# Encoder layer with SSD branch, attention branch, gated merge and feed-forward

A Trainium2 kernel in Tile, and a series of changes to it. Each change is traced through the code, then its result is given.

The kernel normalises and transposes its input into `hTh` and `hTl`. It then loops over eight SSD groups: `ssd_project` and `conv` make B, C and x, `ssd` forms a group's output, `gated_norm` writes it as `yTh` and `yTl`, and `ssd_branch` adds its projection to `ysacc`. Attention, the gated merge, the output projection and the feed-forward layer follow. Matmuls accumulate in eight PSUM banks divided among the tags of `BANKS`; ScalarE and VectorE evacuate, VectorE and GpSimd combine, and every tile's slot passes on only when all accessors of the tile are done. SBUF pools are stacked from two sides, and the Trainium skill ("SBUF — State Buffer") leaves 224 − 16 = 208 KiB usable per partition.

## The inputs

The reference program's inputs, by name, type and shape:

~~~text
x: float32 [1, 512, 1024]
ln0_g: float32 [1024]
ln0_b: float32 [1024]
w_in: float32 [1, 1024, 11328]
conv_w: float32 [1, 5, 4096]
conv_b: float32 [1, 4096]
a_log: float32 [1, 2, 32]
dt_bias: float32 [1, 2, 32]
d_skip: float32 [1, 32]
ssd_norm_w: float32 [1, 2048]
rpb: float32 [1, 16, 15, 31]
w_attn_br: float32 [1, 1024, 1024]
w_ssd_br: float32 [1, 2048, 1024]
b_gate: float32 [1, 2048]
w_o: float32 [1, 1024, 1024]
ln1_g: float32 [1, 1024]
ln1_b: float32 [1, 1024]
w_ff1: float32 [1, 1024, 4096]
w_ff2: float32 [1, 4096, 1024]
ln2_g: float32 [1, 1024]
ln2_b: float32 [1, 1024]
~~~

## The kernel

This version passes the check below. Parts that the changes do not touch are left out, as marked.

~~~python
from contextlib import ExitStack
import numpy as np
import concourse.bass as bass
import concourse.tile as tile
from concourse import mybir
from concourse._compat import with_exitstack
F32 = mybir.dt.float32
F32R = mybir.dt.float32r
I32 = mybir.dt.int32
AF = mybir.ActivationFunctionType
ALU = mybir.AluOpType
PSUM = bass.MemoryType.PSUM
DRAM = bass.MemoryType.DRAM
P = 128
S = 512
D = 1024
NT = S // P
KD = D // P
D_INNER = 2048
D_FF = 4096
NH = 16
HD = 64
GW = 64
G = 8
HPG = 4
SH = 32
CT = 32
OFF_Q, OFF_K, OFF_V, OFF_Z = 0, 1024, 2048, 3072
OFF_X, OFF_B, OFF_C, OFF_DT, OFF_G = 5120, 7168, 8192, 9216, 9280
ALPHA = 2.0 ** 0.25
EPS = 1e-5
RPB_W = 48
BANKS = {"mm": 2, "tr": 2, "cb": 1, "yd": 1, "so": 2}
PC_CW = 0
PC_CB = PC_CW + CT * 5
PC_BG = PC_CB + CT
PC_NW = PC_BG + 16
# ... lines 38 to 41 left out
PC_N = PC_B1 + KD
CC_ID = 0
CC_TF = 128
CC_TB = 256
CC_MI = 384
CC_M0 = 640
CC_N = 896
@with_exitstack
def encoder_layer(ctx, tc, x, w_in, w_attn_br, w_ssd_br, w_o, w_ff1, w_ff2, pcols, rows64,
                  d_skip, ln_rows, rpb_pad, consts, lmask, out, dbg=None):
    nc = tc.nc
    def dump(name, ap):
        if dbg is not None and name in dbg:
            nc.sync.dma_start(dbg[name], ap)
    cp = ctx.enter_context(tc.tile_pool(name="cp", bufs=1))
    wp = ctx.enter_context(tc.tile_pool(name="wp", bufs=2))
    dp = ctx.enter_context(tc.tile_pool(name="dp", bufs=1, space=DRAM))
    psx = ctx.enter_context(tc.tile_pool(name="psx", bufs=1, space=PSUM))
    def split_weights(parts, nk, ncol, name, hi, lo, eng=nc.vector, pool=None, after=None):
        st = (pool or wp).tile([P, nk, ncol], F32, tag="ws", name=f"ws_{name}")
# ... lines 62 to 75 left out
    def weights(parts, nk, ncol, name, eng=nc.vector, pool=None, after=None):
        hi = (pool or wp).tile([P, nk, ncol], F32R, tag="wh", name=f"wh_{name}")
        lo = (pool or wp).tile([P, nk, ncol], F32R, tag="wl", name=f"wl_{name}")
        return split_weights(parts, nk, ncol, name, hi, lo, eng, pool, after)
    def mm3(o, lh, ll, rh, rl, start, stop):
        nc.tensor.matmul(o, lh, rh, start=start, stop=False)
        nc.tensor.matmul(o, ll, rh, start=False, stop=False)
        nc.tensor.matmul(o, lh, rl, start=False, stop=stop)
    def rsqrt(pool, v, n, name, keep=None):
        vh = pool.tile([P, n], F32, tag="rs_v", bufs=2, name=f"rs_v_{name}")
        nc.vector.tensor_scalar(out=vh, in0=v, scalar1=EPS, scalar2=None, op0=ALU.add)
        vn = pool.tile([P, n], F32, tag="rs_n", bufs=2, name=f"rs_n_{name}")
        nc.vector.tensor_scalar(out=vn, in0=vh, scalar1=-0.5, scalar2=None, op0=ALU.mult)
        y = pool.tile([P, n], F32, tag="rs_y", bufs=2, name=f"rs_y_{name}") if keep is None else keep
        nc.vector.tensor_scalar(out=y.bitcast(I32), in0=vh.bitcast(I32), scalar1=-0.5,
                                scalar2=float(0x5F3759DF), op0=ALU.mult, op1=ALU.add)
        t = pool.tile([P, n], F32, tag="rs_t", bufs=2, name=f"rs_t_{name}")
# ... lines 93 to 102 left out
    def layer_norm_core(pool, src, dst, name, keep=None):
        st = pool.tile([P, 2, 6], F32, tag="ln_st", bufs=2, name=f"ln_st_{name}")
        for j in range(2):
            nc.vector.bn_stats(st[:, j, :], src[:, j * 512 : (j + 1) * 512])
        mv, y = keep or (pool.tile([P, 2], F32, tag="ln_mv", bufs=2, name=f"ln_mv_{name}"), None)
        nc.vector.bn_aggr(mv, st)
        r = rsqrt(pool, mv[:, 1:2], 1, name, y)
        nc.vector.tensor_scalar(out=dst, in0=src, scalar1=mv[:, 0:1], scalar2=r, op0=ALU.subtract,
                                op1=ALU.mult)
    hpool = tc.tile_pool(name="hT", bufs=1, reuse_waits="tile")
    xpool = hpool.__enter__()
    hTh = xpool.tile([P, KD, S], F32R, name="hTh")
    hTl = xpool.tile([P, KD, S], F32R, name="hTl")
    ysacc = xpool.tile([P, KD, S], F32, name="ysacc")
    gc = tc.tile_pool(name="gc", bufs=1, reuse_waits="tile")
    gcp = gc.__enter__()
    pa = tc.tile_pool(name="pa", bufs=1, reuse_waits="tile")
    pap = pa.__enter__()
    xts = []
    cst = cp.tile([P, CC_N], F32, name="cst")
    pc = cp.tile([P, PC_N], F32, name="pc")
    for t in range(NT):
        xt = pap.tile([P, D], F32, name=f"xt{t}")
# ... lines 126 to 133 left out
    ones = gcp.tile([P, P], F32, name="ones")
    nc.vector.memset(ones, 1.0)
    eps = cp.tile([P, 1], F32, name="eps")
    nc.vector.memset(eps, EPS)
    warm = cp.tile([P, 1], F32, name="warm")
    nc.scalar.activation(warm, eps, AF.Sqrt)
    def to_channels(xn, t0, nt, gcol, bcol, dsth, dstl, pool, name):
        for k in range(KD):
            tp = psx.tile([P, nt, P], F32, tag="tr", bufs=BANKS["tr"], name=f"tp_{name}_{k}")
            for t in range(nt):
                nc.tensor.transpose(tp[:, t, :], xn[t][:, k * P : (k + 1) * P], ident)
            v = pool.tile([P, nt * P], F32, tag="tc_v", bufs=2, name=f"tc_{name}_{k}")
            nc.scalar.activation(v, tp, AF.Identity, bias=pc[:, bcol + k : bcol + k + 1],
                                 scale=pc[:, gcol + k : gcol + k + 1])
            sl = slice(t0 * P, (t0 + nt) * P)
            nc.vector.tensor_copy(dsth[:, k, sl], v)
            nc.vector.tensor_tensor(out=dstl[:, k, sl], in0=v, in1=dsth[:, k, sl].bitcast(F32),
                                    op=ALU.subtract)
    last = {}
    def in_turn(f, *args, **kw):
        e = f.__self__
        with tc.issue_after(last[e]) if e in last else ExitStack():
            last[e] = f(*args, **kw).ins
    v_, a_ = nc.vector, nc.scalar
    sts = [pap.tile([P, 2, 6], F32, name=f"ln0_st{t}") for t in range(NT)]
    mv = cp.tile([P, NT, 2], F32, name="ln0_mv")
    rs = cp.tile([P, NT, 2], F32, name="ln0_rs")
    ln0 = [(mv[:, t, 0:1], rs[:, t, 0:1]) for t in range(NT)]
    xns = [pap.tile([P, D], F32, name=f"xn{t}") for t in range(NT)]
    dtps = psx.tile([P, S], F32, tag="cb", bufs=BANKS["cb"], name="ps_dt")
    wdt = weights([(w_in, 0, OFF_DT, 64)], KD, 64, "dt", nc.gpsimd, pap)
    banks = (("so", "so", "yd", "tr"), ("tr", "mm", "mm", "so"))
    for t2 in range(2):
# ... lines 167 to 173 left out
        vh = pap.tile([P, 2], F32, name=f"ln0_v{t2}")
        in_turn(a_.activation, vh, mv[:, pr, 1], AF.Sqrt, bias=eps)
        nv = pap.tile([P, 2], F32, name=f"ln0_n{t2}")
# ... lines 177 to 195 left out
        tps = [psx.tile([P, 2, 2, P], F32, tag=b, bufs=BANKS[b], name=f"tp_h0_{t2}_{i}")
# ... lines 197 to 205 left out
        for half, tpx in enumerate((tps0, tps)):
            sl = slice(half * 256, (half + 1) * 256)
            for k in range(KD):
                v = pap.tile([P, 2 * P], F32, tag="tc_v", bufs=6, name=f"tc_h0_{half}_{k}")
# ... lines 210 to 222 left out
    def project(ps, w, col, width=P):
        wh, wl = w
        for k in range(KD):
            mm3(ps, wh[:, k, col : col + width], wl[:, k, col : col + width], hTh[:, k, :],
                hTl[:, k, :], k == 0, k == KD - 1)
    def group_weights(g, after=None, eng=None):
        wb = weights([(w_in, 0, OFF_B + g * P, P), (w_in, 0, OFF_C + g * P, P)], KD, 256, f"bc{g}",
                     nc.gpsimd if eng is None else eng, after=after)
        wx = weights([(w_in, 0, OFF_X + g * 256, 256)], KD, 256, f"x{g}", nc.gpsimd)
        return wb, wx
    w0 = group_weights(0, after, (nc.gpsimd, nc.vector))
    nc.sync.dma_start(cst[:, P:CC_N], consts[:, P:CC_N])
    r64 = gcp.tile([P, 2, 64], F32, name="r64")
    nc.sync.dma_start(r64, rows64.partition_broadcast(P))
    msk = gcp.tile([P, HPG, P], I32, name="msk")
    nc.sync.dma_start(msk, lmask)
    dsk = gcp.tile([P, SH], F32, name="dsk")
    nc.sync.dma_start(dsk, d_skip.partition_broadcast(P))
    pa.__exit__(None, None, None)
    sm = tc.tile_pool(name="sm", bufs=1, side="right", reuse_waits="tile")
    smp = sm.__enter__()
    dtT = smp.tile([64, S], F32, tag="tT", name="dtT")
    nc.scalar.activation(dtT, dtps[:64], AF.Copy)
    tp = psx.tile([P, NT, 64], F32, tag="tr", bufs=BANKS["tr"], name="tp_dt")
    for c in range(NT):
        nc.tensor.transpose(tp[:, c, :], dtT[:, c * P : (c + 1) * P], ident[:64, :64])
    def s64(name):
        return smp.tile([P, NT, 64], F32, name=name)
# ... lines 251 to 272 left out
    dt = gcp.tile([P, NT, 64], F32, name="dt")
    nc.vector.scalar_tensor_tensor(out=dt.rearrange(f2), in0=xb.rearrange(f2), scalar=0.0,
                                   in1=pp.rearrange(f2), op0=ALU.max, op1=ALU.add)
    ea = smp.tile([P, 64], F32, name="ea")
# ... lines 277 to 291 left out
    pcs = psx.tile([P, 2, NT, 64], F32, tag="cb", bufs=BANKS["cb"], name="pcs")
# ... lines 293 to 297 left out
    acsT = smp.tile([64, S], F32, tag="tT", name="acsT")
    for d, tri in ((0, tri_f), (1, tri_b)):
        pt = psx.tile([P, S], F32, tag="so", bufs=BANKS["so"], name=f"ps_acsT{d}")
# ... lines 301 to 304 left out
    acs_d = dp.tile([G, NT, 2, HPG, P], F32, name="acs_d")
# ... lines 306 to 308 left out
    amd = gcp.tile([P, NT, 64], F32, name="amd")
    nc.vector.tensor_tensor(out=amd, in0=acs_ps, in1=ln, op=ALU.subtract)
    eacs = gcp.tile([P, NT, 64], F32, name="eacs")
    nc.scalar.activation(eacs, acs_ps, AF.Exp)
    dec = gcp.tile([P, NT, 64], F32, name="dec")
    nc.scalar.activation(dec, tot_ps, AF.Exp)
    wst = gcp.tile([P, NT, 64], F32, name="wst")
    nc.vector.tensor_tensor(out=wst, in0=tot_ps, in1=amd, op=ALU.subtract)
    nc.scalar.activation(wst, wst, AF.Exp)
    sb = tc.tile_pool(name="sb", bufs=1, reuse_waits="tile")
    sbp = sb.__enter__()
    dump("dt", dt)
    dump("eacs", eacs)
    def by_dir(t, c, g):
        return t[:, c, :].rearrange("p (d h) -> p d h", d=2)[:, :, g * HPG : (g + 1) * HPG]
    def conv(ps, ct, name):
        acc = sbp.tile([P, S], F32, tag="cv", bufs=6, name=f"cv_{name}")
        def tap(j):
            return pc[:, PC_CW + ct * 5 + j : PC_CW + ct * 5 + j + 1]
        nc.scalar.activation(acc, ps, AF.Identity, bias=pc[:, PC_CB + ct : PC_CB + ct + 1],
                             scale=tap(2))
        for j in (0, 1, 3, 4):
            d = j - 2
            o = slice(max(0, -d), S - max(0, d))
            i = slice(max(0, d), S - max(0, -d))
            nc.vector.scalar_tensor_tensor(out=acc[:, o], in0=ps[:, i], scalar=tap(j),
                                           in1=acc[:, o], op0=ALU.mult, op1=ALU.add)
        nc.scalar.activation(acc, acc, AF.Silu)
        return acc
    def ssd_project(g, wb, wx):
        res = []
        for i, (w, col, ct) in enumerate(((wb, 0, 16 + g), (wb, P, 24 + g), (wx, 0, 2 * g),
                                          (wx, P, 2 * g + 1))):
            ps = psx.tile([P, S], F32, tag="mm", bufs=BANKS["mm"], name=f"ps_x{g}_{i}")
            project(ps, w, col)
            res.append(conv(ps, ct, f"{g}_{i}"))
        return res
    def z_project(g):
        wz = weights([(w_in, 0, OFF_Z + g * 256, 256)], KD, 256, f"z{g}", nc.gpsimd)
        sz = sbp.tile([P, NT, 256], F32, tag="sz", name=f"sz{g}")
        for c2 in range(2):
            ps = psx.tile([P, 2, 256], F32, tag="mm", bufs=BANKS["mm"], name=f"ps_z{g}_{c2}")
            for j in range(2):
                c = 2 * c2 + j
                for k in range(KD):
                    mm3(ps[:, j, :], hTh[:, k, c * P : (c + 1) * P], hTl[:, k, c * P : (c + 1) * P],
                        wz[0][:, k, :], wz[1][:, k, :], k == 0, k == KD - 1)
            nc.scalar.activation(sz[:, 2 * c2 : 2 * c2 + 2, :], ps, AF.Silu)
        return sz
    def ssd(g, bT, cT, x0, x1):
        xT = (x0, x1)
        tp = psx.tile([P, NT, P], F32, tag="tr", bufs=BANKS["tr"], name=f"tp_b{g}")
        for c in range(NT):
            nc.tensor.transpose(tp[:, c, :], bT[:, c * P : (c + 1) * P], ident)
        btok = sbp.tile([P, NT, P], F32, tag="btok", name=f"btok{g}")
        nc.scalar.activation(btok, tp, AF.Copy)
        xtok = sbp.tile([P, NT, 256], F32, tag="xtok", name=f"xtok{g}")
        for c2 in range(2):
            tp = psx.tile([P, 2, 256], F32, tag="tr", bufs=BANKS["tr"], name=f"tp_x{g}_{c2}")
# ... lines 368 to 373 left out
        cb = psx.tile([P, NT, P], F32, tag="cb", bufs=BANKS["cb"], name=f"cb{g}")
# ... lines 375 to 377 left out
        cbd = sbp.tile([P, NT], F32, tag="cbd", name=f"cbd{g}")
        junk = sbp.tile([P, P], F32, tag="junk", name=f"junk{g}")
# ... lines 380 to 382 left out
        coef = sbp.tile([P, NT, HPG], F32, tag="coef", name=f"coef{g}")
# ... lines 384 to 388 left out
        hst = sbp.tile([P, NT, 2, 256], F32, tag="hst", name=f"hst{g}")
        hst8 = hst.rearrange("p c d f -> p (c d) f")
        def of_pairs(t, a, step):
            v = t.rearrange("p c (d h) -> p (c d) h", d=2)[:, :, g * HPG : (g + 1) * HPG]
            return v[:, two(a, step)].unsqueeze(3).to_broadcast([P, 2, HPG, HD])
        def two(a, step):
            e = a + 2 * step
            return slice(a, e if e >= 0 else None, step)
        def weighted(c, ds):
            xw = sbp.tile([P, 2, 256], F32, tag="xw", bufs=2, name=f"xw{g}_{c}")
            x4 = xtok[:, c, :].rearrange("p (h q) -> p h q", h=HPG)
            if len(ds) == 2:
                nc.gpsimd.tensor_tensor(
                    out=xw.rearrange("p d (h q) -> p d h q", h=HPG),
                    in0=x4.unsqueeze(1).to_broadcast([P, 2, HPG, HD]), in1=of_pairs(wst, 2 * c, 1),
                    op=ALU.mult)
            else:
                d = ds[0]
                nc.gpsimd.tensor_tensor(
                    out=xw[:, d, :].rearrange("p (h q) -> p h q", h=HPG), in0=x4,
                    in1=by_dir(wst, c, g)[:, d, :].unsqueeze(2).to_broadcast([P, HPG, HD]),
                    op=ALU.mult)
            return xw
        st = psx.tile([P, 2, 256], F32, tag="so", bufs=BANKS["so"], name=f"st{g}_03")
        for d, c in ((0, 0), (1, 3)):
            xw = weighted(c, (d,))
            nc.tensor.matmul(st[:, d, :], btok[:, c, :], xw[:, d, :], start=True, stop=True)
        nc.scalar.activation(hst8[:, two(2, 3), :], st, AF.Copy)
        xws = {1: weighted(1, (0, 1)), 2: weighted(2, (0, 1))}
        for step, (src, dst) in enumerate((((2, 3), (4, -1)), ((4, -1), (6, -5)))):
            st = psx.tile([P, 2, 256], F32, tag="so", bufs=BANKS["so"], name=f"st{g}_{step}")
            for d in range(2):
                c = (1 + step) if d == 0 else (2 - step)
                nc.tensor.matmul(st[:, d, :], btok[:, c, :], xws[c][:, d, :], start=True, stop=True)
            tmp = sbp.tile([P, 2, 256], F32, tag="htmp", name=f"htmp{g}_{step}")
            nc.gpsimd.tensor_tensor(
                out=tmp.rearrange("p d (h q) -> p d h q", h=HPG),
                in0=hst8[:, two(*src), :].rearrange("p d (h q) -> p d h q", h=HPG),
                in1=of_pairs(dec, *src), op=ALU.mult)
            nc.vector.tensor_tensor(out=hst8[:, two(*dst), :], in0=st, in1=tmp, op=ALU.add)
        y = sbp.tile([P, NT, 256], F32, tag="yz", name=f"yz{g}")
        for c2 in range(2):
            cs = slice(2 * c2, 2 * c2 + 2)
            yd = psx.tile([P, 2, 256], F32, tag="yd", bufs=BANKS["yd"], name=f"yd{g}_{c2}")
            for c in (2 * c2, 2 * c2 + 1):
                bc = sbp.tile([P, 2, HPG, P], F32, tag="bc", bufs=4, name=f"bc{g}_{c}")
                nc.sync.dma_start(bc, acs_d[g, c].partition_broadcast(P))
                for d, eng in ((0, nc.vector), (1, nc.gpsimd)):
                    eng.tensor_tensor(
                        out=bc[:, d], in0=bc[:, d],
                        in1=by_dir(amd, c, g)[:, d, :].unsqueeze(2).to_broadcast([P, HPG, P]),
                        op=ALU.subtract)
                nc.vector.copy_predicated(bc[:, 0], msk, bc[:, 1])
                m = bc[:, 1]
                nc.scalar.activation(m, bc[:, 0], AF.Exp)
                nc.vector.tensor_tensor(out=m, in0=m,
                                        in1=cb[:, c : c + 1, :].to_broadcast([P, HPG, P]),
                                        op=ALU.mult)
                for h in range(HPG):
                    nc.tensor.matmul(yd[:, c % 2, h * HD : (h + 1) * HD], m[:, h, :],
                                     xtok[:, c, h * HD : (h + 1) * HD], start=True, stop=True)
            t2 = sbp.tile([P, 2, 256], F32, tag="t2", bufs=2, name=f"t2_{g}_{c2}")
            nc.gpsimd.tensor_tensor(
                out=t2.rearrange("p c (h q) -> p c h q", h=HPG),
                in0=xtok[:, cs, :].rearrange("p c (h q) -> p c h q", h=HPG),
                in1=coef[:, cs, :].unsqueeze(3).to_broadcast([P, 2, HPG, HD]), op=ALU.mult)
            for c in (2 * c2, 2 * c2 + 1):
                ds = [d for d in range(2) if (c, d) not in ((0, 0), (3, 1))]
                yo = psx.tile([P, 2, 256], F32, tag="so", bufs=BANKS["so"], name=f"yo{g}_{c}")
                d0, d1 = ds[0], ds[-1] + 1
                mm = nc.tensor.matmul(yo[:, d0:d1, :], cT[:, c * P : (c + 1) * P], hst[:, c, d0:d1, :],
                                      start=True, stop=True)
                t1 = sbp.tile([P, 2, 256], F32, tag="t1", bufs=2, name=f"t1_{g}_{c}")
                t14, yo4 = (t[:, d0:d1].rearrange("p d (h q) -> p d h q", h=HPG) for t in (t1, yo))
                if len(ds) == 2:
                    ea4 = of_pairs(eacs, 2 * c, 1)
                else:
                    ea4 = by_dir(eacs, c, g)[:, d0:d1, :].unsqueeze(3).to_broadcast(
                        [P, 1, HPG, HD])
                nc.vector.tensor_tensor(out=t14, in0=yo4, in1=ea4, op=ALU.mult)
                for d in ds:
                    nc.gpsimd.tensor_tensor(out=t2[:, c % 2], in0=t2[:, c % 2], in1=t1[:, d],
                                            op=ALU.add)
            for c in (2 * c2, 2 * c2 + 1):
                nc.vector.tensor_tensor(out=y[:, c, :], in0=yd[:, c % 2], in1=t2[:, c % 2],
                                        op=ALU.add)
        return y, mm.ins
    def gated_norm(g, yz, sz):
        ssq = sbp.tile([P, NT], F32, tag="ssq", name=f"ssq{g}")
        for c in range(NT):
            if c % 2 == 0:
                cs = slice(c, c + 2)
                nc.gpsimd.tensor_tensor(out=yz[:, cs], in0=yz[:, cs], in1=sz[:, cs], op=ALU.mult)
            nc.scalar.activation(sz[:, c, :], yz[:, c, :], AF.Square, accum_out=ssq[:, c : c + 1])
        nc.vector.tensor_scalar(out=ssq, in0=ssq, scalar1=1.0 / 256.0, scalar2=None, op0=ALU.mult)
        r = rsqrt(sbp, ssq, NT, f"rms{g}")
        for c in range(NT):
            nc.vector.tensor_scalar(out=yz[:, c, :], in0=yz[:, c, :], scalar1=r[:, c : c + 1],
                                    scalar2=None, op0=ALU.mult)
        dump(f"yn{g}", yz)
        yTh = sbp.tile([P, 2, S], F32R, tag="yTh", name=f"yTh{g}")
        yTl = sbp.tile([P, 2, S], F32R, tag="yTl", name=f"yTl{g}")
        for i in range(2):
            tp = psx.tile([P, NT, P], F32, tag="tr", bufs=BANKS["tr"], name=f"tp_y{g}_{i}")
            for c in range(NT):
                nc.tensor.transpose(tp[:, c, :], yz[:, c, i * P : (i + 1) * P], ident)
            nw = pc[:, PC_NW + 2 * g + i : PC_NW + 2 * g + i + 1]
            nc.scalar.activation(yTh[:, i, :], tp, AF.Copy, scale=nw)
            nc.vector.scalar_tensor_tensor(out=yTl[:, i, :], in0=tp.rearrange("p c s -> p (c s)"),
                                           scalar=nw, in1=yTh[:, i, :].bitcast(F32), op0=ALU.mult,
                                           op1=ALU.subtract)
        return yTh, yTl
    def ssd_branch(g, yh, yl):
        e = nc.vector if g >= G - 2 else nc.gpsimd
        wh, wl = weights([(w_ssd_br, g * 256, 0, D)], 2, D, f"sbr{g}", e)
        for d in range(KD):
            ps = psx.tile([P, S], F32, tag="mm", bufs=BANKS["mm"], name=f"ps_sbr{g}_{d}")
            for k in range(2):
                mm3(ps, wh[:, k, d * P : (d + 1) * P], wl[:, k, d * P : (d + 1) * P], yh[:, k, :],
                    yl[:, k, :], k == 0, k == 1)
            if g == 0:
                nc.scalar.activation(ysacc[:, d, :], ps, AF.Copy)
            else:
                nc.vector.tensor_tensor(out=ysacc[:, d, :], in0=ps, in1=ysacc[:, d, :], op=ALU.add)
    def merge_gates(d2, br):
        wg = weights([(w_in, 0, OFF_G + br * D + d2 * 256, 256)], KD, 256, f"g{d2}_{br}")
        gt = gep.tile([P, 2, S], F32, tag="gt", bufs=4, name=f"gt{d2}_{br}")
        for j in range(2):
            d = 2 * d2 + j
            ps = psx.tile([P, S], F32, tag="mm", bufs=BANKS["mm"], name=f"ps_g{d}_{br}")
            project(ps, wg, j * P)
            nc.scalar.activation(gt[:, j, :], ps, AF.Sigmoid,
                                 bias=pc[:, PC_BG + br * KD + d : PC_BG + br * KD + d + 1])
        return gt
    nxt = ssd_project(0, *w0)
    for g in range(G):
        y, last_mm = ssd(g, *nxt)
        done = ys if g else None
        ys = gated_norm(g, y, z_project(g))
        if g + 1 < G:
            nxt = ssd_project(g + 1, *group_weights(g + 1))
        if g == 0:
            sm.__exit__(None, None, None)
            ge = tc.tile_pool(name="ge", bufs=1, side="right", reuse_waits="tile")
            gep = ge.__enter__()
            gates = [[merge_gates(0, br) for br in range(2)]]
        if g == G - 1:
            with tc.issue_after(last_mm):
                ssd_branch(g - 1, *done)
        if g != G - 2:
            ssd_branch(g, *ys)
    sb.__exit__(None, None, None)
    gc.__exit__(None, None, None)
    dump("ysacc", ysacc)
    apool = tc.tile_pool(name="ap", bufs=1, reuse_waits="tile")
    app = apool.__enter__()
    aT = app.tile([P, KD, S], F32, tag="aT", name="aT")
    vpool = tc.tile_pool(name="vp", bufs=1, reuse_waits="tile")
    vpp = vpool.__enter__()
    vhl = vpp.tile([P, 4, NH // 2, 4, HD], F32R, name="vhl")
    hb = tc.tile_pool(name="hb", bufs=1, reuse_waits="tile")
    hbp = hb.__enter__()
    hBh = hbp.tile([P, KD, S], F32R, name="hBh")
    hBl = hbp.tile([P, KD, S], F32R, name="hBl")
# ... lines 553 to 557 left out
    for s in range(4):
        wv = weights([(w_in, 0, OFF_V + s * 256, 256)], KD, 256, f"v{s}")
        for b2 in range(2):
            ps = psx.tile([P, 2, 256], F32, tag="mm", bufs=BANKS["mm"], name=f"ps_v{s}_{b2}")
            for j in range(2):
                bs = slice((2 * b2 + j) * P, (2 * b2 + j + 1) * P)
                for k in range(KD):
                    mm3(ps[:, j, :], hBh[:, k, bs], hBl[:, k, bs],
                        wv[0][:, k, :], wv[1][:, k, :], k == 0, k == KD - 1)
            for j in range(2):
                b, prs = 2 * b2 + j, slice(2 * s, 2 * s + 2)
                pv4 = ps[:, j, :].rearrange("p (r h q) -> p r h q", r=2, h=2)
                hi = vhl[:, b, prs, 0:4:3, :]
                nc.scalar.activation(hi, pv4, AF.Copy)
                nc.vector.tensor_tensor(out=vhl[:, b, prs, 1:3, :], in0=pv4, in1=hi.bitcast(F32),
                                        op=ALU.subtract)
    hb.__exit__(None, None, None)
    at = tc.tile_pool(name="at", bufs=1, reuse_waits="tile")
    atp = at.__enter__()
    def q_views(src, dst):
        s3 = src.rearrange("p (r c) -> p r c", r=8)[:, ::-1, :]
        s4 = s3[:, :, 8:56].rearrange("p r (m i) -> p m r i", m=3)
        return ([(s4[:, m, :, ::-1], dst[:, m + 1]) for m in range(3)]
                + [(s3[:, :, 56:64][:, :, ::-1], dst[:, 0, :, 8:16]),
                   (s3[:, :, 0:8][:, :, ::-1], dst[:, 0, :, 0:8])])
    for pr in range(NH // 2):
        wqk = weights([(w_in, 0, OFF_Q + pr * P, P), (w_in, 0, OFF_K + pr * P, P)], KD, 256, f"qk{pr}")
        psq = psx.tile([P, S], F32, tag="mm", bufs=BANKS["mm"], name=f"ps_q{pr}")
        project(psq, wqk, 0)
        qf = atp.tile([P, S], F32, tag="qf", name=f"qf{pr}")
        nc.scalar.activation(qf, psq, AF.Copy, scale=0.125)
        qs = atp.tile([P, 2, 4, 8, 16], F32R, tag="qs", name=f"qs{pr}")
# ... lines 590 to 596 left out
        psk = psx.tile([P, S], F32, tag="mm", bufs=BANKS["mm"], name=f"ps_k{pr}")
        project(psk, wqk, P)
        kf = atp.tile([P, S], F32, tag="kf", name=f"kf{pr}")
        nc.scalar.activation(kf, psk, AF.Copy)
        kh = atp.tile([P, 2, S], F32R, tag="kh", name=f"kh{pr}")
        kl = atp.tile([P, S], F32R, tag="kl", name=f"kl{pr}")
# ... lines 603 to 608 left out
        for hh in range(2):
# ... lines 610 to 612 left out
            raw = atp.tile([P, 8, 32], F32, tag="raw", bufs=2, name=f"raw{h}")
# ... lines 614 to 618 left out
            bias = atp.tile([P, 2, 2, 8, 16], F32, tag="bias", name=f"bias{h}")
# ... lines 620 to 628 left out
            sc = atp.tile([P, 4, 256], F32, tag="sc", bufs=2, name=f"sc{h}")
            mx = atp.tile([P, 4], F32, tag="mx", bufs=2, name=f"mx{h}")
            sums = atp.tile([P, 4], F32, tag="sums", bufs=2, name=f"sums{h}")
            for m2 in range(2):
                pss = psx.tile([P, 2, 256], F32, tag="so", bufs=BANKS["so"], name=f"pss{h}_{m2}")
# ... lines 634 to 654 left out
            for b2 in range(2):
                tp = psx.tile([P, 2, 2, P], F32, tag="tr", bufs=BANKS["tr"], name=f"tp_p{h}_{b2}")
# ... lines 657 to 663 left out
                pth = atp.tile([P, 2, 2, P], F32R, tag="pth", bufs=3, name=f"pth{h}_{b2}")
                ptl = atp.tile([P, 2, 2, P], F32R, tag="ptl", bufs=3, name=f"ptl{h}_{b2}")
# ... lines 666 to 668 left out
            po = psx.tile([P, 4, P], F32, tag="yd", bufs=BANKS["yd"], name=f"po{h}")
            def pv(b, w0, nw, m0, start, stop):
                th, tl = (t[:, b % 2, w0 : w0 + nw, :] for t in pts[b // 2])
                v = vhl[:, b, pr, 2 * hh : 2 * hh + 2, :]
                nc.tensor.matmul(po[:, m0 : m0 + nw, :], v, th, start=start, stop=False)
                nc.tensor.matmul(po[:, m0 : m0 + nw, :], v, tl, start=False, stop=stop)
# ... lines 675 to 679 left out
            low = atp.tile([P, 4, P], F32, tag="low", name=f"low{h}")
# ... lines 681 to 688 left out
    agp = tc.tile_pool(name="ag", bufs=1, reuse_waits="tile")
    ag = agp.__enter__()
    aTh = ag.tile([P, KD, S], F32R, name="aTh")
    aTl = ag.tile([P, KD, S], F32R, name="aTl")
# ... lines 693 to 696 left out
    ya = app.tile([P, KD, S], F32, tag="aT", name="ya")
    for d2 in range(4):
# ... lines 699 to 701 left out
        for j in range(2):
            d = 2 * d2 + j
            ps = psx.tile([P, S], F32, tag="mm", bufs=BANKS["mm"], name=f"ps_abr{d}")
# ... lines 705 to 709 left out
    rx0 = tc.tile_pool(name="rx0", bufs=1, side="right", reuse_waits="tile")
    rx0p = rx0.__enter__()
    rows0 = rx0p.tile([P, 2, D], F32, name="rows0")
    def first_norm(t, xt, eng):
        nc.sync.dma_start(xt, x[t * P : (t + 1) * P, :])
        mean, rstd = ln0[t]
        eng.tensor_scalar(out=xt, in0=xt, scalar1=mean, scalar2=rstd, op0=ALU.subtract,
                                op1=ALU.mult)
        eng.tensor_tensor(out=xt, in0=xt, in1=rows0[:, 0, :], op=ALU.mult)
        eng.tensor_tensor(out=xt, in0=xt, in1=rows0[:, 1, :], op=ALU.add)
        return xt
    gp = tc.tile_pool(name="gp", bufs=1, side="right", reuse_waits="tile")
    gpp = gp.__enter__()
    mgh = gpp.tile([P, KD, S], F32R, name="mgh")
    mgl = gpp.tile([P, KD, S], F32R, name="mgl")
    for d2 in range(4):
        if d2 > 1:
            gates.append([merge_gates(d2, br) for br in range(2)])
        ga, gs = gates[d2]
        for j in range(2):
            d = 2 * d2 + j
            g0, g1 = ga[:, j, :], gs[:, j, :]
            nc.gpsimd.tensor_tensor(out=g1, in0=g1, in1=ysacc[:, d, :], op=ALU.mult)
            nc.vector.tensor_tensor(out=g0, in0=ya[:, d, :], in1=g0, op=ALU.mult)
            nc.vector.tensor_tensor(out=g0, in0=g0, in1=g1, op=ALU.add)
            nc.scalar.activation(mgh[:, d, :], g0, AF.Copy)
            nc.vector.tensor_tensor(out=mgl[:, d, :], in0=g0, in1=mgh[:, d, :].bitcast(F32),
                                    op=ALU.subtract)
        if d2 == 0:
            for i in range(2):
                nc.sync.dma_start(rows0[:, i, :], ln_rows[i].partition_broadcast(P))
        if d2 == 2:
            h0 = {t: first_norm(t, rx0p.tile([P, D], F32, name=f"xr{t}"), nc.vector)
                  for t in range(2)}
    def row(i):
        r = gep.tile([P, D], F32, tag="gt", bufs=4, name=f"row{i}")
        nc.sync.dma_start(r, ln_rows[i].partition_broadcast(P))
        return r
    row1 = [row(2), row(3)]
    dump("mgh", mgh.bitcast(F32))
    apool.__exit__(None, None, None)
    hpool.__exit__(None, None, None)
    fp = ctx.enter_context(tc.tile_pool(name="fp", bufs=1, reuse_waits="tile"))
    h1Th = fp.tile([P, KD, S], F32R, tag="h1Th", name="h1Th")
    h1Tl = fp.tile([P, KD, S], F32R, tag="h1Tl", name="h1Tl")
    acc = [fp.tile([P, D], F32, name=f"acc{t}") for t in range(NT)]
    h0.update({t: first_norm(t, acc[t], nc.gpsimd) for t in (2, 3)})
    ep = tc.tile_pool(name="ep", bufs=1, reuse_waits="tile")
    epp = ep.__enter__()
    def ff1_half(w1, j, ps, half):
        c = slice(half * 256, (half + 1) * 256)
        for k in range(KD):
            mm3(ps[:, c], w1[0][:, k, j * P : (j + 1) * P], w1[1][:, k, j * P : (j + 1) * P],
                h1Th[:, k, c], h1Tl[:, k, c], k == 0, k == KD - 1)
    for t2 in range(2):
        toks = (2 * t2, 2 * t2 + 1)
        for s in range(4):
            cs = slice(s * 256, (s + 1) * 256)
            wo = weights([(w_o, 0, s * 256, 256)], KD, 256, f"o{t2}_{s}")
            tag = ("mm", "so")[s % 2]
            pss = {t: psx.tile([P, 256], F32, tag=tag, bufs=BANKS[tag], name=f"ps_o{t}_{s}")
                   for t in toks}
            for k in range(KD):
                for t in toks:
                    ts_ = slice(t * P, (t + 1) * P)
                    mm3(pss[t], mgh[:, k, ts_], mgl[:, k, ts_], wo[0][:, k, :], wo[1][:, k, :],
                        k == 0, k == KD - 1)
            for t in toks:
                nc.vector.scalar_tensor_tensor(out=h0[t][:, cs], in0=h0[t][:, cs], scalar=ALPHA,
                                               in1=pss[t], op0=ALU.mult, op1=ALU.add)
        if t2:
            early = []
            for s in range(2):
                w1 = weights([(w_ff1, 0, s * 256, 256)], KD, 256, f"f1_0_{s}")
                for j in range(2):
                    tag = ("so", "yd", "cb", "so")[2 * s + j]
                    ps = psx.tile([P, S], F32, tag=tag, bufs=BANKS[tag], name=f"ps_f1_0_{2 * s + j}")
# ... lines 787 to 798 left out
    ffp = ctx.enter_context(tc.tile_pool(name="ffp", bufs=1, reuse_waits="tile"))
    NQ = D_FF // D
    for fq in range(NQ):
        last = fq == NQ - 1
        gh = ffp.tile([P, KD, S], F32R, tag="gh", bufs=2, name=f"gh{fq}")
        gl = ffp.tile([P, KD, S], F32R, tag="gl", bufs=2, name=f"gl{fq}")
        for s in range(4):
            if fq or s > 1:
                w1 = weights([(w_ff1, 0, fq * D + s * 256, 256)], KD, 256, f"f1_{fq}_{s}")
            for j in range(2):
# ... lines 809 to 812 left out
                else:
                    ps = psx.tile([P, S], F32, tag="mm", bufs=BANKS["mm"], name=f"ps_f1_{fq}_{f}")
# ... lines 815 to 817 left out
                rl = ffp.tile([P, S], F32, tag="rl", bufs=2, name=f"rl{fq}_{f}")
# ... lines 819 to 821 left out
                nc.vector.tensor_tensor(out=gl[:, f, :], in0=rl, in1=gh[:, f, :].bitcast(F32),
                                        op=ALU.subtract)
        def ff2(ps, t, wh, wl):
            ts_ = slice(t * P, (t + 1) * P)
            for k in range(KD):
                mm3(ps, gh[:, k, ts_], gl[:, k, ts_], wh[:, k, :], wl[:, k, :], k == 0, k == KD - 1)
        if not last:
            for s in range(4):
                w2 = weights([(w_ff2, fq * D, s * 256, 256)], KD, 256, f"f2_{fq}_{s}")
                cs = slice(s * 256, (s + 1) * 256)
                for t in range(NT):
                    ps = psx.tile([P, 256], F32, tag="mm", bufs=BANKS["mm"], name=f"ps_f2_{fq}_{s}_{t}")
                    ff2(ps, t, *w2)
                    if fq == 0:
                        nc.vector.scalar_tensor_tensor(out=acc[t][:, cs], in0=acc[t][:, cs],
                                                       scalar=ALPHA, in1=ps, op0=ALU.mult,
                                                       op1=ALU.add)
                    else:
                        nc.vector.tensor_tensor(out=acc[t][:, cs], in0=ps, in1=acc[t][:, cs],
                                                op=ALU.add)
    r0 = (NQ - 1) * D
    w2h = ffp.tile([P, KD, 512], F32R, tag="gh", bufs=2, name="w2h")
    w2l = ffp.tile([P, KD, 512], F32R, tag="gl", bufs=2, name="w2l")
# ... lines 845 to 848 left out
    for s in range(2, 4):
        slabs.append((s * 256, 256) + weights([(w_ff2, r0, s * 256, 256)], KD, 256, f"f2_3_{s}"))
    for t in range(NT):
        st = ffp.tile([P, 3, 6], F32, tag="ln2_st", bufs=2, name=f"ln2_st{t}")
        for i, (c0, n, wh, wl) in enumerate(slabs):
            ps = psx.tile([P, n], F32, tag="mm", bufs=BANKS["mm"], name=f"ps_f2_3_{t}_{i}")
            ff2(ps, t, wh, wl)
            cs = slice(c0, c0 + n)
            nc.vector.tensor_tensor(out=acc[t][:, cs], in0=ps, in1=acc[t][:, cs], op=ALU.add)
            nc.vector.bn_stats(st[:, i, :], acc[t][:, cs])
        mv = ffp.tile([P, 2], F32, tag="ln2_mv", bufs=2, name=f"ln2_mv{t}")
        nc.vector.bn_aggr(mv, st)
        r = rsqrt(ffp, mv[:, 1:2], 1, f"2_{t}")
        for c in range(2):
            cs = slice(c * 512, (c + 1) * 512)
            nc.vector.scalar_tensor_tensor(out=acc[t][:, cs], in0=acc[t][:, cs], scalar=mv[:, 0:1],
                                           in1=row2[0][:, cs], op0=ALU.subtract, op1=ALU.mult)
            nc.vector.scalar_tensor_tensor(out=acc[t][:, cs], in0=acc[t][:, cs], scalar=r,
                                           in1=row2[1][:, cs], op0=ALU.mult, op1=ALU.add)
            nc.sync.dma_start(out[t * P : (t + 1) * P, cs], acc[t][:, cs])
    ge.__exit__(None, None, None)
def constants():
    i = np.arange(P)
    c = np.zeros((P, CC_N), np.float32)
    c[:, CC_ID : CC_ID + P] = np.eye(P)
    c[:, CC_TF : CC_TF + P] = i[:, None] <= i[None, :]
    c[:, CC_TB : CC_TB + P] = i[:, None] >= i[None, :]
    qi = 15 - i % 16
    for half in range(2):
        j = half * 16 + i % 16
        d = j[None, :] - qi[:, None]
        ok = (d >= 0) & (d <= 15)
        c[:, CC_MI + half * P : CC_MI + (half + 1) * P] = np.where(ok, 0.0, -1e30)
        ok = np.broadcast_to((qi[:, None] >= 8) == (half == 0), (P, P))
        c[:, CC_M0 + half * P : CC_M0 + (half + 1) * P] = np.where(ok, 0.0, -1e30)
    lm = np.broadcast_to((i[None, :] < i[:, None])[:, None, :], (P, HPG, P)).astype(np.int32)
    return c, np.ascontiguousarray(lm)
def lay_out(inp):
    def cols(v, n):
        return v.reshape(n, P).T
    a = {k: np.asarray(v) for k, v in inp.items()}
    cw = a["conv_w"][0].reshape(5, CT, P).transpose(2, 1, 0).reshape(P, CT * 5)
    pcols = np.concatenate(
        [cw, cols(a["conv_b"][0], CT), cols(a["b_gate"][0], 16), cols(a["ssd_norm_w"][0], 16),
         cols(a["ln0_g"], KD), cols(a["ln0_b"], KD), cols(a["ln1_g"][0], KD),
         cols(a["ln1_b"][0], KD)], axis=1)
    c, lm = constants()
    arrays = {
        "x": a["x"][0], "w_in": a["w_in"][0], "w_attn_br": a["w_attn_br"][0],
        "w_ssd_br": a["w_ssd_br"][0], "w_o": a["w_o"][0], "w_ff1": a["w_ff1"][0],
        "w_ff2": a["w_ff2"][0], "pcols": pcols,
        "rows64": np.concatenate([a["dt_bias"].reshape(1, 64), a["a_log"].reshape(1, 64)]),
# ... lines 901 to 907 left out
def kernel(**inputs):
    import concourse.bacc as bacc
    from concourse.bass_utils import run_bass_kernel_spmd
    nc = bacc.Bacc("TRN2", target_bir_lowering=False, num_devices=1)
    arrays = {f"in_{k}": v for k, v in lay_out(inputs).items()}
    args = [nc.dram_tensor(k, v.shape, mybir.dt.from_np(v.dtype), kind="ExternalInput").ap()
            for k, v in arrays.items()]
    args.append(nc.dram_tensor("out_0", (S, D), F32, kind="ExternalOutput").ap())
    with tile.TileContext(nc, schedule_with_timeline_sim=True) as tc:
        encoder_layer(tc, *args)
    r = run_bass_kernel_spmd(nc, [arrays], core_ids=[0])
    return r.results[0]["out_0"].reshape(1, S, D)
~~~

## The check

Each version is built for the chip and then run in the instruction-level simulator with its race detector on. The run must end, and the outputs must be finite and agree with the reference within bounds. A version can fail by a data race (a PSUM bank conflict among them), a semaphore race, a deadlock, NaN or inf, wrong values, a read of memory that it has not written, or a refusal by the build. The simulator fills memory that was never written with NaN and refuses most reads of bytes that still belong to an earlier tile. Tile gives a tile its slot at its first write; tiles of one tag take their slots in the order in which the code first writes them, while other ready work may be reordered; a deadlock over slots is found when the kernel is built.

## Change 1, to the kernel above

~~~diff
--- before.py
+++ after.py
@@ -486,8 +486,8 @@
             nc.vector.tensor_scalar(out=yz[:, c, :], in0=yz[:, c, :], scalar1=r[:, c : c + 1],
                                     scalar2=None, op0=ALU.mult)
         dump(f"yn{g}", yz)
-        yTh = sbp.tile([P, 2, S], F32R, tag="yTh", name=f"yTh{g}")
-        yTl = sbp.tile([P, 2, S], F32R, tag="yTl", name=f"yTl{g}")
+        yTh = sbp.tile([P, 2, S], F32R, tag=f"yTh{g % 2}", name=f"yTh{g}")
+        yTl = sbp.tile([P, 2, S], F32R, tag=f"yTl{g % 2}", name=f"yTl{g}")
         for i in range(2):
             tp = psx.tile([P, NT, P], F32, tag="tr", bufs=BANKS["tr"], name=f"tp_y{g}_{i}")
             for c in range(NT):
~~~

The change gives `yTh` and `yTl` two tags each, chosen by `g % 2`, so consecutive groups write their normalised outputs to separate buffers. Two things are to be checked: whether `sbp` with the two added tags fits in SBUF beside every pool open at the same time, and whether `ssd_branch(g - 1, *done)` in the last group still reads what `gated_norm` wrote for group `G - 2`.

Per partition, the printed tiles make 4.625 KiB in `cp`, 48 in `wp` (three tags of two 8 KiB slots), 48 in `hT` and 8.125 in `gc`. `sb` counted 72.875 KiB. Two further tags of one 4 KiB tile each bring it to 80.875, and the sum to 189.625. `ge` adds four `gt` slots of 4 KiB, which gives 205.625 of 208. `sm` is closed before `ge` opens; while it is open, about 18 KiB remain for its 2 KiB `tT` slot, `ea` and the 1 KiB tiles of `s64`. The pools fit unless `s64`, whose calls are left out, makes about sixteen tiles or more.

At g = 7, `done = ys if g else None` takes group 6's tiles before `gated_norm` rebinds `ys`. Those tiles sit in `yTh0` and `yTl0`, and group 7 writes `yTh1` and `yTl1`. The slot of `yTh7` was last held by `yTh5`, whose last readers are the matmuls of the call at g = 5, which are not behind `last_mm`. `last_mm` itself reads `cT` and `hst`, neither made from a `yTh` tile. The deferred call therefore reads group 6 intact.

Verdict: it passes the check.

Result: the version passed the check.

## Change 2, to the kernel above

~~~diff
--- before.py
+++ after.py
@@ -431,7 +431,7 @@
             cs = slice(2 * c2, 2 * c2 + 2)
             yd = psx.tile([P, 2, 256], F32, tag="yd", bufs=BANKS["yd"], name=f"yd{g}_{c2}")
             for c in (2 * c2, 2 * c2 + 1):
-                bc = sbp.tile([P, 2, HPG, P], F32, tag="bc", bufs=4, name=f"bc{g}_{c}")
+                bc = sbp.tile([P, 2, HPG, P], F32, tag="bc", bufs=3, name=f"bc{g}_{c}")
                 nc.sync.dma_start(bc, acs_d[g, c].partition_broadcast(P))
                 for d, eng in ((0, nc.vector), (1, nc.gpsimd)):
                     eng.tensor_tensor(
~~~

The change lowers the number of buffers behind tag `bc` from four to three, while each call of `ssd` still writes four such tiles. Two things are to be checked: whether the fourth `bc` DMA of a group waits until the `yd` matmuls have read the tile formerly in its slot, and whether the release of that slot depends on nothing that itself waits for the fourth tile.

A `bc` tile is written first by its DMA. Two subtractions, `copy_predicated`, the `Exp` activation and the product with `cb` follow, and four matmuls into `yd` read it last. The slot is released only when all of these are done, and tiles of the tag take slots in code order. With three slots, `bc{g}_3` follows `bc{g}_0`, so its DMA waits for the four matmuls that read `m` of chunk 0.

Those matmuls need `amd`, `msk`, `cb{g}`, `xtok` and the one bank of `yd{g}_0`. That bank comes from `yd{g-1}_1` once the `y[:, c, :]` additions of the preceding group have read it. `bc{g}_3` feeds only `yd{g}_1`, whose bank comes after `yd{g}_0` has been added to `t2`, and `t2` is built from `coef`, `xtok` and the `yo` matmuls on `hst`. None of these reads `bc{g}_3`. The next group's `bc{g+1}_0` waits for `bc{g}_1` in the same way. Every wait in the tag points back to earlier tiles, so the 32 tiles form a chain and no circle.

Verdict: it passes the check.

Result: the version passed the check.

## Change 3, on top of change 1

~~~diff
--- before.py
+++ after.py
@@ -322,16 +322,19 @@
     def by_dir(t, c, g):
         return t[:, c, :].rearrange("p (d h) -> p d h", d=2)[:, :, g * HPG : (g + 1) * HPG]
     def conv(ps, ct, name):
+        raw = sbp.tile([P, S], F32, tag="cvr", bufs=3, name=f"cvr_{name}")
         acc = sbp.tile([P, S], F32, tag="cv", bufs=6, name=f"cv_{name}")
         def tap(j):
             return pc[:, PC_CW + ct * 5 + j : PC_CW + ct * 5 + j + 1]
-        nc.scalar.activation(acc, ps, AF.Identity, bias=pc[:, PC_CB + ct : PC_CB + ct + 1],
-                             scale=tap(2))
+        nc.scalar.activation(raw, ps, AF.Copy)
+        nc.vector.tensor_scalar(out=acc, in0=raw, scalar1=tap(2),
+                                scalar2=pc[:, PC_CB + ct : PC_CB + ct + 1], op0=ALU.mult,
+                                op1=ALU.add)
         for j in (0, 1, 3, 4):
             d = j - 2
             o = slice(max(0, -d), S - max(0, d))
             i = slice(max(0, d), S - max(0, -d))
-            nc.vector.scalar_tensor_tensor(out=acc[:, o], in0=ps[:, i], scalar=tap(j),
+            nc.vector.scalar_tensor_tensor(out=acc[:, o], in0=raw[:, i], scalar=tap(j),
                                            in1=acc[:, o], op0=ALU.mult, op1=ALU.add)
         nc.scalar.activation(acc, acc, AF.Silu)
         return acc
@@ -498,21 +501,27 @@
                                            scalar=nw, in1=yTh[:, i, :].bitcast(F32), op0=ALU.mult,
                                            op1=ALU.subtract)
         return yTh, yTl
-    def ssd_branch(g, yh, yl):
-        e = nc.vector if g >= G - 2 else nc.gpsimd
-        wh, wl = weights([(w_ssd_br, g * 256, 0, D)], 2, D, f"sbr{g}", e)
-        for d in range(KD):
-            ps = psx.tile([P, S], F32, tag="mm", bufs=BANKS["mm"], name=f"ps_sbr{g}_{d}")
-            for k in range(2):
-                mm3(ps, wh[:, k, d * P : (d + 1) * P], wl[:, k, d * P : (d + 1) * P], yh[:, k, :],
-                    yl[:, k, :], k == 0, k == 1)
-            if g == 0:
-                nc.scalar.activation(ysacc[:, d, :], ps, AF.Copy)
-            else:
-                nc.vector.tensor_tensor(out=ysacc[:, d, :], in0=ps, in1=ysacc[:, d, :], op=ALU.add)
+    def ssd_branch(g0, parts):
+        e = nc.vector if g0 + len(parts) == G else nc.gpsimd
+        nk = 2 * len(parts)
+        cols = D * 2 // nk
+        for c0 in range(0, D, cols):
+            wh, wl = weights([(w_ssd_br, g0 * 256, c0, cols)], nk, cols, f"sbr{g0}_{c0}", e)
+            for j in range(cols // P):
+                d = c0 // P + j
+                ps = psx.tile([P, S], F32, tag="mm", bufs=BANKS["mm"], name=f"ps_sbr{g0}_{d}")
+                for k in range(nk):
+                    yh, yl = parts[k // 2]
+                    mm3(ps, wh[:, k, j * P : (j + 1) * P], wl[:, k, j * P : (j + 1) * P],
+                        yh[:, k % 2, :], yl[:, k % 2, :], k == 0, k == nk - 1)
+                if g0 == 0:
+                    nc.scalar.activation(ysacc[:, d, :], ps, AF.Copy)
+                else:
+                    nc.vector.tensor_tensor(out=ysacc[:, d, :], in0=ps, in1=ysacc[:, d, :],
+                                            op=ALU.add)
     def merge_gates(d2, br):
         wg = weights([(w_in, 0, OFF_G + br * D + d2 * 256, 256)], KD, 256, f"g{d2}_{br}")
-        gt = gep.tile([P, 2, S], F32, tag="gt", bufs=4, name=f"gt{d2}_{br}")
+        gt = geps[d2 % 2].tile([P, 2, S], F32, tag="gt", bufs=2, name=f"gt{d2}_{br}")
         for j in range(2):
             d = 2 * d2 + j
             ps = psx.tile([P, S], F32, tag="mm", bufs=BANKS["mm"], name=f"ps_g{d}_{br}")
@@ -521,24 +530,28 @@
                                  bias=pc[:, PC_BG + br * KD + d : PC_BG + br * KD + d + 1])
         return gt
     nxt = ssd_project(0, *w0)
+    ys = []
     for g in range(G):
         y, last_mm = ssd(g, *nxt)
-        done = ys if g else None
-        ys = gated_norm(g, y, z_project(g))
+        if g == G - 1:
+            with tc.issue_after(last_mm):
+                ssd_branch(G - 3, ys[-2:])
+        ys.append(gated_norm(g, y, z_project(g)))
         if g + 1 < G:
             nxt = ssd_project(g + 1, *group_weights(g + 1))
         if g == 0:
             sm.__exit__(None, None, None)
             ge = tc.tile_pool(name="ge", bufs=1, side="right", reuse_waits="tile")
-            gep = ge.__enter__()
+            geps = [ge.__enter__()]
             gates = [[merge_gates(0, br) for br in range(2)]]
-        if g == G - 1:
-            with tc.issue_after(last_mm):
-                ssd_branch(g - 1, *done)
-        if g != G - 2:
-            ssd_branch(g, *ys)
+        if g in (0, G - 1):
+            ssd_branch(g, ys[-1:])
+        elif g % 2 == 0 and g < G - 2:
+            ssd_branch(g - 1, ys[-2:])
     sb.__exit__(None, None, None)
     gc.__exit__(None, None, None)
+    ge1 = tc.tile_pool(name="ge1", bufs=1, side="right", reuse_waits="tile")
+    geps.append(ge1.__enter__())
     dump("ysacc", ysacc)
     apool = tc.tile_pool(name="ap", bufs=1, reuse_waits="tile")
     app = apool.__enter__()
@@ -742,7 +755,7 @@
             h0 = {t: first_norm(t, rx0p.tile([P, D], F32, name=f"xr{t}"), nc.vector)
                   for t in range(2)}
     def row(i):
-        r = gep.tile([P, D], F32, tag="gt", bufs=4, name=f"row{i}")
+        r = geps[i // 2 % 2].tile([P, D], F32, tag="gt", bufs=2, name=f"row{i}")
         nc.sync.dma_start(r, ln_rows[i].partition_broadcast(P))
         return r
     row1 = [row(2), row(3)]
@@ -866,6 +879,7 @@
             nc.vector.scalar_tensor_tensor(out=acc[t][:, cs], in0=acc[t][:, cs], scalar=r,
                                            in1=row2[1][:, cs], op0=ALU.mult, op1=ALU.add)
             nc.sync.dma_start(out[t * P : (t + 1) * P, cs], acc[t][:, cs])
+    ge1.__exit__(None, None, None)
     ge.__exit__(None, None, None)
 def constants():
     i = np.arange(P)
~~~

The change runs `conv` from an SBUF copy `raw`, makes `ssd_branch` sum groups mostly in pairs, and splits the gate tiles between pools `ge` and `ge1`. Two things are to be checked: whether both tiles of each pair keep their `yTh` and `yTl` slots until `ssd_branch` has read them, and whether `geps[1]` exists before its first use and closes in stack order.

The calls take group 0 at g = 0, groups 1 and 2 at g = 2, groups 3 and 4 at g = 4, groups 5 and 6 at g = 7 before `gated_norm`, and then group 7. Each group enters once, and `g0 == 0` writes `ysacc` first. A pair is one odd and one even group, so it uses both tags. `yTh3` and `yTh4` follow the call at g = 2, and `yTh5` and `yTh6` follow the call at g = 4. `yTh6` has its slot without waiting for the deferred call. Of the `yTh` tiles only `yTh7` waits for that call, and `last_mm` reads `cT` and `hst`, not `yTh7`. Both slots last until their reads.

`geps` is created with `ge` at g = 0, where `merge_gates(0, br)` takes index 0. `geps.append` stands right after `sb` and `gc` close, ahead of attention, the merge loop, `row(2)` and `row(3)`, and so ahead of every use of index 1. `ge1` closes before `ge`, the reverse of opening. `sb`, now 86.875 KiB with `cvr` and the doubled tags, leaves `ge` at 8 KiB inside 208: the total is 203.625.

Verdict: it passes the check.

Result: the version passed the check.

## Change 4, on top of change 3

~~~diff
--- before.py
+++ after.py
@@ -434,7 +434,7 @@
             cs = slice(2 * c2, 2 * c2 + 2)
             yd = psx.tile([P, 2, 256], F32, tag="yd", bufs=BANKS["yd"], name=f"yd{g}_{c2}")
             for c in (2 * c2, 2 * c2 + 1):
-                bc = sbp.tile([P, 2, HPG, P], F32, tag="bc", bufs=4, name=f"bc{g}_{c}")
+                bc = sbp.tile([P, 2, HPG, P], F32, tag="bc", bufs=3, name=f"bc{g}_{c}")
                 nc.sync.dma_start(bc, acs_d[g, c].partition_broadcast(P))
                 for d, eng in ((0, nc.vector), (1, nc.gpsimd)):
                     eng.tensor_tensor(
@@ -501,27 +501,25 @@
                                            scalar=nw, in1=yTh[:, i, :].bitcast(F32), op0=ALU.mult,
                                            op1=ALU.subtract)
         return yTh, yTl
-    def ssd_branch(g0, parts):
-        e = nc.vector if g0 + len(parts) == G else nc.gpsimd
-        nk = 2 * len(parts)
-        cols = D * 2 // nk
-        for c0 in range(0, D, cols):
-            wh, wl = weights([(w_ssd_br, g0 * 256, c0, cols)], nk, cols, f"sbr{g0}_{c0}", e)
-            for j in range(cols // P):
-                d = c0 // P + j
-                ps = psx.tile([P, S], F32, tag="mm", bufs=BANKS["mm"], name=f"ps_sbr{g0}_{d}")
-                for k in range(nk):
+    def ssd_branch(g2, parts):
+        e = nc.vector if g2 == G // 2 - 1 else nc.gpsimd
+        for s in range(2):
+            wh, wl = weights([(w_ssd_br, g2 * 512, s * 512, 512)], 4, 512, f"sbr{g2}_{s}", e)
+            for j in range(4):
+                d = 4 * s + j
+                ps = psx.tile([P, S], F32, tag="mm", bufs=BANKS["mm"], name=f"ps_sbr{g2}_{d}")
+                for k in range(4):
                     yh, yl = parts[k // 2]
                     mm3(ps, wh[:, k, j * P : (j + 1) * P], wl[:, k, j * P : (j + 1) * P],
-                        yh[:, k % 2, :], yl[:, k % 2, :], k == 0, k == nk - 1)
-                if g0 == 0:
+                        yh[:, k % 2, :], yl[:, k % 2, :], k == 0, k == 3)
+                if g2 == 0:
                     nc.scalar.activation(ysacc[:, d, :], ps, AF.Copy)
                 else:
                     nc.vector.tensor_tensor(out=ysacc[:, d, :], in0=ps, in1=ysacc[:, d, :],
                                             op=ALU.add)
     def merge_gates(d2, br):
         wg = weights([(w_in, 0, OFF_G + br * D + d2 * 256, 256)], KD, 256, f"g{d2}_{br}")
-        gt = geps[d2 % 2].tile([P, 2, S], F32, tag="gt", bufs=2, name=f"gt{d2}_{br}")
+        gt = gep.tile([P, 2, S], F32, tag="gt", bufs=4, name=f"gt{d2}_{br}")
         for j in range(2):
             d = 2 * d2 + j
             ps = psx.tile([P, S], F32, tag="mm", bufs=BANKS["mm"], name=f"ps_g{d}_{br}")
@@ -530,28 +528,24 @@
                                  bias=pc[:, PC_BG + br * KD + d : PC_BG + br * KD + d + 1])
         return gt
     nxt = ssd_project(0, *w0)
-    ys = []
+    ys = {}
     for g in range(G):
         y, last_mm = ssd(g, *nxt)
         if g == G - 1:
             with tc.issue_after(last_mm):
-                ssd_branch(G - 3, ys[-2:])
-        ys.append(gated_norm(g, y, z_project(g)))
+                ssd_branch(G // 2 - 2, (ys[G - 4], ys[G - 3]))
+        ys[g] = gated_norm(g, y, z_project(g))
         if g + 1 < G:
             nxt = ssd_project(g + 1, *group_weights(g + 1))
         if g == 0:
             sm.__exit__(None, None, None)
             ge = tc.tile_pool(name="ge", bufs=1, side="right", reuse_waits="tile")
-            geps = [ge.__enter__()]
+            gep = ge.__enter__()
             gates = [[merge_gates(0, br) for br in range(2)]]
-        if g in (0, G - 1):
-            ssd_branch(g, ys[-1:])
-        elif g % 2 == 0 and g < G - 2:
-            ssd_branch(g - 1, ys[-2:])
+        if g % 2 and g != G - 3:
+            ssd_branch(g // 2, (ys[g - 1], ys[g]))
     sb.__exit__(None, None, None)
     gc.__exit__(None, None, None)
-    ge1 = tc.tile_pool(name="ge1", bufs=1, side="right", reuse_waits="tile")
-    geps.append(ge1.__enter__())
     dump("ysacc", ysacc)
     apool = tc.tile_pool(name="ap", bufs=1, reuse_waits="tile")
     app = apool.__enter__()
@@ -755,7 +749,7 @@
             h0 = {t: first_norm(t, rx0p.tile([P, D], F32, name=f"xr{t}"), nc.vector)
                   for t in range(2)}
     def row(i):
-        r = geps[i // 2 % 2].tile([P, D], F32, tag="gt", bufs=2, name=f"row{i}")
+        r = gep.tile([P, D], F32, tag="gt", bufs=4, name=f"row{i}")
         nc.sync.dma_start(r, ln_rows[i].partition_broadcast(P))
         return r
     row1 = [row(2), row(3)]
@@ -879,7 +873,6 @@
             nc.vector.scalar_tensor_tensor(out=acc[t][:, cs], in0=acc[t][:, cs], scalar=r,
                                            in1=row2[1][:, cs], op0=ALU.mult, op1=ALU.add)
             nc.sync.dma_start(out[t * P : (t + 1) * P, cs], acc[t][:, cs])
-    ge1.__exit__(None, None, None)
     ge.__exit__(None, None, None)
 def constants():
     i = np.arange(P)
~~~

The change pairs the groups in `ssd_branch` as even with following odd, cuts `bc` to three buffers, and returns the gates to one pool `ge`. Two things are to be checked: whether every group enters `ysacc` exactly once with `g2 == 0` written first, and whether `yTh4` can free its slot for `yTh6` when its reader is queued behind `last_mm` of group 7.

At g = 1 the groups 0 and 1 are summed, at g = 3 the groups 2 and 3. `g != G - 3` skips g = 5, and g = 7 sums 4 and 5, then 6 and 7. `d = 4 * s + j` reaches all eight blocks, and `g2 == 0` comes first with its `Copy`. The first place holds.

Tag `yTh0` has one slot, held by `yTh4` until the matmuls of pair 4, 5 have read it. These are traced under `tc.issue_after(last_mm)`, so they come behind the last `yo` matmul of `ssd(7)`. `gated_norm(6)` has transposed into `tp_y6_0` and `tp_y6_1`, which fill both `tr` banks. Their first reader, the activation that writes `yTh[:, i, :]`, waits for the slot of `yTh4`.

`tr` tiles are first written in code order, so `tp_b7` stands behind these two and finds 0 of 2 banks free. Without it there is no `btok7`, no `st`, no `hst` and no `last_mm`. The circle closes: `yTh6` waits for `yTh4`, `yTh4` for `last_mm`, `last_mm` for `tp_b7`, `tp_b7` for a `tp_y6` bank, and that bank for `yTh6`.

Verdict: it deadlocks.

Result: the version deadlocked.

~~~text
DeadlockException: Deadlock detected!
Tile bc7_3_4134 (needed by I-4135, InstDMACopy from kernel.py::438) is waiting for a slot of tag 'bc' of pool 'sb' (bufs=3); all of that tag's slots are held by bc7_0_4085, bc7_1_4096, bc7_2_4123.
Tile yTh6_3855 (needed by I-3862, InstActivation from kernel.py::499) is waiting for a slot of tag 'yTh0' of pool 'sb' (bufs=1); all of that tag's slots are held by yTh4_2971.
Tile tp_b7_4024 (needed by I-4025, InstMatmult from kernel.py::365) is waiting for a slot of tag 'tr' of pool 'psx' (bufs=2); all of that tag's slots are held by tp_y6_0_3857, tp_y6_1_3864.
Tile wh_z7_4288 (needed by I-4292, InstActivation from kernel.py::72) is waiting for a slot of tag 'wh' of pool 'wp' (bufs=2); all of that tag's slots are held by wh_sbr2_0_4160, wh_sbr2_1_4224.
[cut]
~~~

## Change 5, on top of change 3

~~~diff
--- before.py
+++ after.py
@@ -489,8 +489,8 @@
             nc.vector.tensor_scalar(out=yz[:, c, :], in0=yz[:, c, :], scalar1=r[:, c : c + 1],
                                     scalar2=None, op0=ALU.mult)
         dump(f"yn{g}", yz)
-        yTh = sbp.tile([P, 2, S], F32R, tag=f"yTh{g % 2}", name=f"yTh{g}")
-        yTl = sbp.tile([P, 2, S], F32R, tag=f"yTl{g % 2}", name=f"yTl{g}")
+        yTh = sbp.tile([P, 2, S], F32R, tag="yTh", name=f"yTh{g}")
+        yTl = sbp.tile([P, 2, S], F32R, tag="yTl", name=f"yTl{g}")
         for i in range(2):
             tp = psx.tile([P, NT, P], F32, tag="tr", bufs=BANKS["tr"], name=f"tp_y{g}_{i}")
             for c in range(NT):
~~~

The change puts `yTh` and `yTl` of all groups back under one tag each, with the pool's single buffer, while `ssd_branch` keeps its calls on pairs of groups. Two things are to be checked: whether both tiles of a pair can hold slots until `ssd_branch` reads them, and whether the single-group calls for groups 0 and 7 read their tiles before the slots pass on.

`sbp` has `bufs=1`, so all eight `yTh` tiles now share one slot. At g = 0, `ssd_branch(0, ys[-1:])` reads, of these tiles, only `yTh0`; the slot comes free and `yTh1` takes it. At g = 1 no call is made. At g = 2, `gated_norm` must write `yTh2`, and only after it in the code comes `ssd_branch(1, ys[-2:])`, the reader of `yTh1`.

In that call every `ps` accumulates k = 0, 1 from `yTh1` and k = 2, 3 from `yTh2`. `yTh1` is released only after its reads for all eight values of `d`. The tag `mm` has two banks: `ps_sbr1_0` and `ps_sbr1_1` take both, and each is freed by the addition into `ysacc`, which needs the finished sum. `ps_sbr1_2` therefore cannot begin, and six of the eight outputs have yet to read `yTh1`.

The circle: `yTh2` waits for the 1 of 1 slot of `yTh1`; `yTh1` waits for the outputs from `d` = 2 on; these wait for an `mm` bank; both banks wait for k = 2, which reads `yTh2`. The single call for group 7 is never reached.

Verdict: it deadlocks.

Result: the version deadlocked.

~~~text
DeadlockException: Deadlock detected!
Tile bc4_0_2703 (needed by I-2704, InstDMACopy from kernel.py::438) is waiting for a slot of tag 'bc' of pool 'sb' (bufs=4); all of that tag's slots are held by bc3_0_2261, bc3_1_2272, bc3_2_2299, bc3_3_2310.
Tile yTh2_1903 (needed by I-1910, InstActivation from kernel.py::499) is waiting for a slot of tag 'yTh' of pool 'sb' (bufs=1); all of that tag's slots are held by yTh1_1461.
Tile ps_sbr1_2_2108 (needed by I-2109, InstMatmult from kernel.py::81) is waiting for a slot of tag 'mm' of pool 'psx' (bufs=2); all of that tag's slots are held by ps_sbr1_0_2080, ps_sbr1_1_2094.
Tile tp_b3_2200 (needed by I-2201, InstMatmult from kernel.py::365) is waiting for a slot of tag 'tr' of pool 'psx' (bufs=2); all of that tag's slots are held by tp_y2_0_1905, tp_y2_1_1912.
[cut]
~~~

## Change 6, to the kernel above

~~~diff
--- before.py
+++ after.py
@@ -322,11 +322,14 @@
     def by_dir(t, c, g):
         return t[:, c, :].rearrange("p (d h) -> p d h", d=2)[:, :, g * HPG : (g + 1) * HPG]
     def conv(ps, ct, name):
+        raw = sbp.tile([P, S], F32, tag="cvr", bufs=3, name=f"cvr_{name}")
         acc = sbp.tile([P, S], F32, tag="cv", bufs=6, name=f"cv_{name}")
         def tap(j):
             return pc[:, PC_CW + ct * 5 + j : PC_CW + ct * 5 + j + 1]
-        nc.scalar.activation(acc, ps, AF.Identity, bias=pc[:, PC_CB + ct : PC_CB + ct + 1],
-                             scale=tap(2))
+        nc.scalar.activation(raw, ps, AF.Copy)
+        nc.vector.tensor_scalar(out=acc, in0=raw, scalar1=tap(2),
+                                scalar2=pc[:, PC_CB + ct : PC_CB + ct + 1], op0=ALU.mult,
+                                op1=ALU.add)
         for j in (0, 1, 3, 4):
             d = j - 2
             o = slice(max(0, -d), S - max(0, d))
~~~

The change makes `conv` copy `ps` into a new SBUF tile `raw` and form the centre tap and bias from it with `tensor_scalar`, while the other taps still read `ps`. Two things are to be checked: whether three `cvr` buffers fit in SBUF with the rest of `sbp` and the other open pools, and whether `acc` holds centre tap plus bias before the outer taps add to it.

A `cvr` tile is [P, S] F32, 2 KiB, so three take 6 KiB and `sb` grows from 72.875 to 78.875. With `cp` 4.625, `wp` 48, `hT` 48 and `gc` 8.125, that is 187.625 KiB; `ge` with four 4 KiB slots makes 203.625 of 208. A group calls `conv` four times, and the fourth `raw` waits only for the first one's single reader, the `tensor_scalar`. The space and the slots hold.

The `Copy` activation writes all 512 columns of `raw` from `ps`. `tensor_scalar` multiplies by `tap(2)`, adds the bias column and writes all of `acc`, the same `scale * in + bias` as the `Identity` it replaces. Its two scalars are columns of `pc`, both F32, so they share a dtype, as the Trainium skill ("DVE: scalar operands, raw-bit mode, write accounting and state across instructions") requires. Each tap reads `acc[:, o]` as `in1` and writes it back, so it depends on the `tensor_scalar` through those bytes and the scheduler orders it with a wait, though both run on VectorE. `ps` keeps its `mm` bank through the `Copy` and all four taps.

Verdict: it passes the check.

Result: the version passed the check.
